# A change to a kernel

A Trainium2 kernel in raw Bass. Each change is traced through the code before it is run; then its result is given, and at the end why.

## The inputs

From the reference program:

~~~python
D_MODEL = 1024
BATCH = 1
SEQ = 256
DEPTH = 2
GMLP_GROUPS = 8
GMLP_GROUP_DIM = 64
GMLP_WIDTH = GMLP_GROUPS * GMLP_GROUP_DIM
CHUNK = 128
MLA_HEADS = 8
QK_NOPE_DIM = 64
QK_ROPE_DIM = 32
V_HEAD_DIM = 64
Q_LORA_RANK = 384
KV_LORA_RANK = 256
QK_HEAD_DIM = QK_NOPE_DIM + QK_ROPE_DIM
MLA_WIDTH = MLA_HEADS * V_HEAD_DIM
ROPE_THETA = 10000.0
Q_BLOCK = 128
IN_SPLITS = (
    GMLP_WIDTH,
    2 * GMLP_WIDTH,
    2 * GMLP_WIDTH + Q_LORA_RANK,
    2 * GMLP_WIDTH + Q_LORA_RANK + KV_LORA_RANK,
    2 * GMLP_WIDTH + Q_LORA_RANK + KV_LORA_RANK + QK_ROPE_DIM,
    2 * GMLP_WIDTH + Q_LORA_RANK + KV_LORA_RANK + QK_ROPE_DIM + D_MODEL,
)
IN_TOTAL = 2 * GMLP_WIDTH + Q_LORA_RANK + KV_LORA_RANK + QK_ROPE_DIM + 2 * D_MODEL
DENSE_FF = 2752
N_EXPERTS = 8
TOP_K = 2
EXPERT_FF = 3584
MOE_BLOCK = 128
N_DENSE = (DEPTH + 1) // 2
N_MOE = DEPTH // 2
EPS = 1e-6
kernel_name = "hybrid_gmlp_mla_moe_block"
_drawn_inputs = setup_inputs
def setup_inputs(seed: int = 0) -> dict:
    key = jax.random.key(seed)
    ks = iter(jax.random.split(key, 32))
    L, D = DEPTH, D_MODEL
    def nrm(shape, scale):
        return jax.random.normal(next(ks), shape, jnp.float32) * scale
    return {
        "x": nrm((BATCH, SEQ, D), 1.0),
        "c": nrm((BATCH, D), 1.0),
        "positions": jnp.broadcast_to(jnp.arange(SEQ, dtype=jnp.int32)[None, :], (BATCH, SEQ)),
        "ada_w": nrm((L, D, 6 * D), D ** -0.5),
        "ada_b": nrm((L, 6 * D), 0.02),
        "norm_mix_pre": 1.0 + nrm((L, D), 0.05),
        "norm_mix_post": 1.0 + nrm((L, D), 0.05),
        "norm_ffn_pre": 1.0 + nrm((L, D), 0.05),
        "norm_ffn_post": 1.0 + nrm((L, D), 0.05),
        "w_in": nrm((L, D, IN_TOTAL), D ** -0.5),
        "gmlp_ln_g": 1.0 + nrm((L, GMLP_WIDTH), 0.05),
        "gmlp_ln_b": nrm((L, GMLP_WIDTH), 0.02),
        "gmlp_ws": nrm((L, GMLP_GROUPS, CHUNK, CHUNK), CHUNK ** -0.5),
        "gmlp_bs": 1.0 + nrm((L, GMLP_GROUPS, CHUNK), 0.02),
        "mla_q_norm": 1.0 + nrm((L, Q_LORA_RANK), 0.05),
        "mla_w_uq": nrm((L, Q_LORA_RANK, MLA_HEADS * QK_HEAD_DIM), Q_LORA_RANK ** -0.5),
        "mla_kv_norm": 1.0 + nrm((L, KV_LORA_RANK), 0.05),
        "mla_w_ukv": nrm((L, KV_LORA_RANK, MLA_HEADS * (QK_NOPE_DIM + V_HEAD_DIM)), KV_LORA_RANK ** -0.5),
        "w_branch_a": nrm((L, GMLP_WIDTH, D), GMLP_WIDTH ** -0.5),
        "w_branch_b": nrm((L, MLA_WIDTH, D), MLA_WIDTH ** -0.5),
        "w_out": nrm((L, D, D), D ** -0.5),
        "ffn_w_gate": nrm((N_DENSE, D, DENSE_FF), D ** -0.5),
        "ffn_w_up": nrm((N_DENSE, D, DENSE_FF), D ** -0.5),
        "ffn_w_down": nrm((N_DENSE, DENSE_FF, D), DENSE_FF ** -0.5),
        "moe_router": nrm((N_MOE, D, N_EXPERTS), D ** -0.5),
        "moe_router_bias": nrm((N_MOE, N_EXPERTS), 0.01),
        "moe_w1": nrm((N_MOE, N_EXPERTS, D, EXPERT_FF), D ** -0.5),
        "moe_w3": nrm((N_MOE, N_EXPERTS, D, EXPERT_FF), D ** -0.5),
        "moe_w2": nrm((N_MOE, N_EXPERTS, EXPERT_FF, D), EXPERT_FF ** -0.5),
    }
def setup_inputs(seed=0):
    import zlib
    import numpy as np
    out = dict(_drawn_inputs(seed))
    spreads = {}
    factors = {'mla_q_norm': 5.888, 'gmlp_ln_b': 2.67}
    for name, (base, spread) in spreads.items():
        noise = np.random.default_rng([zlib.crc32(name.encode()), seed]).standard_normal(out[name].shape)
        drawn = base * np.exp(spread * noise) if base else spread * noise
        out[name] = __import__('jax').numpy.asarray(drawn.astype(out[name].dtype))
    for name, factor in factors.items():
        out[name] = (out[name] * factor).astype(out[name].dtype)
    return out
~~~

## The kernel

This version passes the check below. Parts that the changes do not touch are left out, as marked.

~~~python
import itertools
from contextlib import ExitStack
import numpy as np
import concourse.bass as bass
from concourse import mybir
P = 128
D = 1024
SEQ = 256
T = SEQ // P
K = D // P
L = 2
GROUPS, GDIM = 8, 64
# ... lines 13 to 23 left out
FF_TILES = [(g, c) for g, w in enumerate(FF_SIZES) for c in range((w + P - 1) // P)]
# ... lines 25 to 31 left out
GRP = 512
NG = FF_EXP // GRP
SPARE = 4
ITEMS = EXPERTS + SPARE
CH = 2048
# ... lines 37 to 70 left out
UNIT_AT = {u: i for i, u in enumerate(UNIT_ORDER)}
def mixer_chunks(l):
# ... lines 73 to 83 left out
    for name in GATE_ORDER:
        out.append((name, "w_" + name[:2], (l, int(name[2])), CH))
    out += [(f"wo{j}", "w_o", (l, j), CH) for j in range(4)]
    return [((f"m{l}." + n), t, i, e) for n, t, i, e in out]
def ffn_chunks():
    out = []
    for j, w in enumerate(FF_SIZES):
        at = FF_SIZES[:j].count(w)
        for kind in ("fg", "fu"):
# ... lines 93 to 97 left out
CHUNK = {name: s for s, (name, _, _, _) in enumerate(WEIGHTS)}
# ... lines 99 to 106 left out
def stream():
    out = [("first", 0, k) for k in range(K)]
    for s in range(PLAIN, NW):
        for a, (_, _, at) in enumerate(ADA_AT):
            if s in at:
                out.append(("ada", a, at.index(s)))
        out.append(("w", s, 0))
    return out
STREAM = stream()
RAW_OF = {(kind, n, q): r for r, (kind, n, q) in enumerate(STREAM)}
# ... lines 117 to 123 left out
def raw_ring():
    out, free, fills, last = [], [(0, slot) for slot in FIRST_PLACES], [0] * PLACES, [None] * PLACES
    turn = {slot: k for k, slot in enumerate(FIRST_PLACES)}
# ... lines 127 to 129 left out
    def take(r, slot, full):
        free.append((r + (1 if r < NR and STREAM[r][0] != "w" else HELD), slot))
        out.append((slot, full, fills[full], last[slot]))
        last[slot] = r
    for r in range(NR + ITEMS * PER_ITEM):
# ... lines 135 to 137 left out
        for z in range(2 if in_pair(r) else 1):
            if c + z in JOINS:
                free.append((-1, JOINS[c + z]))
# ... lines 141 to 154 left out
LAST_IN = [max(r for r, (s, *_) in enumerate(RING) if s == slot) for slot in range(PLACES)]
GATES = [(l, v) for l, v in ADA if v in (G_M, G_F)]
def spot(kind, g, half=1):
    if kind == "w2":
        c = 6 * (g + 1) + 4 + half
    else:
        c = 6 * g + (0 if kind == "w1" else 2) + half
    return c if c < 4 else c - 2
def item_order():
    out = []
    for g in range(NG):
        out += [(spot(kind, g, h), kind, g, h) for kind in ("w1", "w3") for h in range(2)]
        if g:
            out += [(spot("w2", g - 1, h), "w2", g - 1, h) for h in range(2)]
    return out
LAST = [(PER_ITEM - 2 + h, "w2", NG - 1, h) for h in range(2)]
# ... lines 171 to 174 left out
UNITS_ALL = EXPERTS * NG
SMALL_ITEMS = (0,) + tuple(range(LARGE, EXPERTS))
# ... lines 177 to 179 left out
def units():
    out, at = [], [0, 0]
    for n in range(UNITS_ALL):
        small = n in SMALL_AT
        item, g = divmod(at[small], NG)
        out.append(((SMALL_ITEMS if small else LARGE_ITEMS)[item], g))
        at[small] += 1
    return out
UNITS = units()
FIRST = {i: UNITS.index((i, 0)) for i in range(EXPERTS)}
FINAL = {i: UNITS.index((i, NG - 1)) for i in range(EXPERTS)}
END = EXPERTS - 1
SMALL = [i in SMALL_ITEMS for i, _ in UNITS]
N_LARGE = [SMALL[:n].count(False) for n in range(UNITS_ALL + 1)]
N_SMALL = [SMALL[:n].count(True) for n in range(UNITS_ALL + 1)]
PREPS = (0, 1, 5, 2, 6, 3, 7, 4)
PREP_OF = {i: p for p, i in enumerate(PREPS)}
PREP_AT = {i: (n, n + 1, n + 2, n + 3) for i, n in {1: 2, 5: 5, 2: 10, 6: 18, 3: 23, 7: 30, 4: 35}.items()}
SELECT_AT, ROWS_AT = ({at[z]: i for i, at in PREP_AT.items()} for z in range(2))
TURN_AT = {at[2 + h]: (i, h) for i, at in PREP_AT.items() for h in range(2)}
FINISH = sorted((i for i in range(EXPERTS) if i != END), key=FINAL.get)
FINISHED = {i: f + 1 for f, i in enumerate(FINISH)}
FINISH_AT = {FINAL[i] + 2: i for i in FINISH}
CLEAR_AT = PREP_AT[END][1] + 1
ROWS_OUT = {}
for _n in range(UNITS_ALL):
    if _n in FINISH_AT:
        ROWS_OUT[FINISH_AT[_n]] = 16 * (len(ROWS_OUT) + 1)
    if _n == CLEAR_AT:
        ROWS_OUT[END] = 16 * (len(ROWS_OUT) + 1)
ALL_ROWS = max(ROWS_OUT.values())
def same_kind_before(order, i):
# ... lines 212 to 221 stand in the diff
SPLIT_CHUNKS = [c for c in range(ITEMS * PER_ITEM) if c not in PLAIN_CHUNKS]
SPLIT_NO = {c: z for z, c in enumerate(SPLIT_CHUNKS)}
Y_BANK = (3, 5)
X_FIRST = (4, 7, 4, 7)
X_BANK = (1, 3)
CQ_BANK, KR_BANK, V_BANK, U_BANK = (0, 5), (1, 6), (2, 3), (4, 7)
FG_BANK, FU_BANK = (0, 1), (2, 7)
R_BANK = (0, 5)
GATHER_BANK = (7, 6, 1, 2)
QT_BANK, KT_BANK = (1, 2, 3, 4), (5, 6, 0, 1)
S_BANK = {0: 2, 2: 3, 3: 4, 1: 5, 4: 0, 5: 1}
PT_BANK = {0: 2, 2: 3, 3: 4, 1: 5, 4: 4, 5: 5}
BR_BANK = (0, 1, 2, 4)
GATE_BANK = {("a", 0): (6, 7), ("b", 0): (3, 7), ("a", 1): (6, 4), ("b", 1): (3, 7)}
MERGED_BANK = ((4, 6), (0, 7))
AB_BANK = ((5, 0), (1, 2))
def build(nc, A, out):
    with ExitStack() as ctx:
        def sb(name, shape, dt=f32):
            return ctx.enter_context(nc.sbuf_tensor(name, shape, dt))
        def sem(name):
            return ctx.enter_context(nc.semaphore(name))
        def place():
            return -(-nc.sbuf_base // 32) * 32
# ... lines 246 to 252 left out
        r3 = sb("r3", [P, T * D])
# ... lines 254 to 259 left out
        gate_m = sb("gate_m", [P, D])
# ... lines 261 to 272 left out
        before = sb("before", [P, P])
# ... lines 274 to 302 left out
        ps = ctx.enter_context(nc.psum_tensor("ps", [P, 8, 512], f32))
# ... lines 304 to 312 left out
        k_tok = r4[:, 0:T * HEADS * QKD].rearrange("p (t h d) -> p t h d", t=T, h=HEADS)
        pT = r3[:, 0:4 * 512].rearrange("p (u s) -> p u s", u=4)
        lat = r4[:, 0:T * LATC * P].rearrange("p (t d) -> p t d", t=T)
        S = r4[:, :].rearrange("p (u s) -> p u s", u=4)
        v_tok = r5[:, :].rearrange("p (t d) -> p t d", t=T)
        qT = r6[0:QKD, 0:HEADS * SEQ].rearrange("p (h s) -> p h s", h=HEADS)
        kT = r6[0:QKD, HEADS * SEQ:2 * HEADS * SEQ].rearrange("p (h s) -> p h s", h=HEADS)
        ln_g, ln_b = r6[:, HEADS * SEQ:HEADS * SEQ + GW], r6[:, HEADS * SEQ + GW:HEADS * SEQ + 2 * GW]
        merged = r6[:, HEADS * SEQ:2 * HEADS * SEQ].rearrange("p (t d) -> p t d", t=T)
        y_exp = r6[:, 0:T * D].rearrange("p (t d) -> p t d", t=T)
        xn = r6[:, T * D:2 * T * D].rearrange("p (t d) -> p t d", t=T)
        o_sb = xn
        x_rows = cbc
        ws = r7[:, :].rearrange("p (g t) -> p g t", g=GROUPS)
        gate_f = r7
        c_row = r7[0:1, :]
        x_scaled = r7[:, :].rearrange("p (t d) -> p t d", t=T)
        early = [r4[:, 320:320 + 2 * (QR + KVR + ROPE)], r3[:, 0:2 * GW], r6[:, 0:1344], r3[:, 1024:1024 + 2 * GW],
                 r6[:, 1344:2688], r5[:, 0:2 * GW], r6[:, 2688:4032], gate_m[:, 0:2 * GW]]
        diag = r4[:, 4 * 512 - T * P:].rearrange("p (t s) -> p t s", t=T)
        slots_i, eidx_i = r4[:, 0:P].bitcast(i32), r4[:, P:P + EXPERTS].bitcast(i32)
        tok_i = r4[:, P + EXPERTS:P + EXPERTS + T].bitcast(i32)
        ang = r4[:, 2 * P:2 * P + T * HALF].rearrange("p (t d) -> p t d", t=T)
        hs = [(r2 if g == NG - 1 else r3)[:, at:at + GRP] for g in range(NG)
# ... lines 337 to 342 stand in the diff
        y_rows = {False: r5[:, :], True: gate_m[:, 0:GRP]}
        no_rows = r3[:, 1536:1536 + GRP]
        half_rows_y = rows_y.rearrange("r (q d) -> (r q) d", q=2)
        E = EXPERTS
        def routing_tiles():
            at = [0]
            def tile(*shape):
                n = int(np.prod(shape))
                v = r4[:, 1024 + at[0]:1024 + at[0] + n]
                at[0] += n
                return v.rearrange("p (a b) -> p a b", a=shape[0]) if len(shape) == 2 else (
                    v.rearrange("p (a b c) -> p a b c", a=shape[0], b=shape[1]) if len(shape) == 3 else v)
            ex, sel, lg, rank = tile(T, E), tile(T, E), tile(T, E), tile(T, E)
            wra, wrb = tile(K, E), tile(K, E)
            at[0] += K * E
            bw, base = tile(E), tile(E)
            cmp, eq = tile(T, E, E), tile(T, E, E)
            second, ov, orank, ee, one, w3 = tile(1), tile(E), tile(E), tile(E, E), tile(SPARE, E), tile(T, SPARE, E)
            which = ee[:, 0:SPARE, :]
            info_f = tile(ITEMS + 1)
            slot_x, gate_x, over = tile(T, E), tile(T, E), tile(T, E)
            cnt, order, capx, perm = tile(E), tile(E), tile(E), tile(E, E)
            which_choice, choice_tab = tile(T, E, E), tile(T, E)
            return (ex, sel, lg, rank, wra, wrb, bw, base, cmp, eq, second, ov, orank, ee, one, w3, which, info_f, slot_x, gate_x,
# ... lines 367 to 372 left out
        def hT_small(n):
            return b_whole[0][:, 6:8, 0:P] if n == UNITS_ALL - 1 else b_whole[0][:, 4:6, 0:P]
# ... lines 375 to 429 left out
        used = sem("used")
# ... lines 431 to 455 left out
        m_gt, m_gtc, m_silu, m_hb, m_t, m_hh, m_h = (sem(n) for n in ("m_gt", "m_gtc", "m_silu", "m_hb", "m_t", "m_hh", "m_h"))
# ... lines 457 to 463 left out
        m_sm = sem("m_sm")
# ... lines 465 to 471 left out
        def _(sp):
# ... lines 473 to 499 left out
            for r, (kind, n, q) in enumerate(STREAM):
# ... lines 501 to 508 left out
                if kind == "first":
                    src, e = A["w_first"][q], CH
                elif kind == "ada":
                    l, v = ADA[n]
                    src, e = A["w_ada"][l, v, q], CH
                else:
                    _, t, (a, b), e = WEIGHTS[n]
                    src = A[t][a, b]
                sp.dma_start(raw_of(r, e), src).then_inc(raw_full[RING[r][0]], 16)
                if kind == "first":
                    early_load(q)
            def moe_load(r, kind, e, g, half):
                paired = in_pair(r)
                if paired and half:
                    return
                at = slice(0, 2 * CH) if paired else slice(half * CH, (half + 1) * CH)
                slot_free(r)
                if paired:
                    slot_free(r + 1)
                src = A["moe_" + kind]
                src = src[e, g, :, at] if isinstance(e, int) else \
                    src[bass.ds(e, 1), g, :, at].rearrange("e p n -> p (e n)")
                sp.dma_start(pair_of(r) if paired else raw_of(r), src).then_inc(raw_full[RING[r][1]], 16)
            expert = {0: 0}
            def unit_loads(n, kinds):
                for kind in kinds:
                    i, g = UNITS[n]
                    for half in range(2):
                        moe_load(NR + unit_chunk(n, kind, half), kind, expert[i], g, half)
# ... lines 538 to 551 stand in the diff
                    at = slice(half * 512, (half + 1) * 512)
                    sp.dma_start(out[0, t * P:(t + 1) * P, at], o_sb[:, t, at]).then_inc(out_done, 16)
            sp.wait_ge(route_ready, 1)
            spare = sp.value_load(info[0:1, ITEMS:ITEMS + 1], min_val=0, max_val=SPARE)
            store(0)
            with sp.If(spare > 0):
                for i in range(EXPERTS, ITEMS):
                    with sp.If(spare > i - EXPERTS):
                        item_loads(i, sp.value_load(info[0:1, i:i + 1], min_val=0, max_val=EXPERTS - 1))
                store(1)
                sp.wait_ge(out_done, 128)
            sp.wait_ge(out_done, 64)
        @block.gpsimd
        def _(pool):
            def load_ws(l):
                pool.dma_start(r7[:, :], A["ws"][l]).then_inc(ws_in, 16)
            def load_ln(l):
                pool.dma_start(ln_g, A["ln_g"][l:l + 1].to_broadcast([P, GW])).then_inc(ln_in, 16)
                pool.dma_start(ln_b, A["ln_b"][l:l + 1].to_broadcast([P, GW])).then_inc(ln_in, 16)
            def spread_gate(g, dst, s):
                pool.wait_ge(gv_ready, g + 1)
                pool.dma_start(gate_rows[g], gv[:, g, :]).then_inc(gate_out, 16)
                pool.wait_ge(gate_out, 16 * (g + 1))
                pool.dma_start(dst[:, :], gate_rows[g:g + 1].rearrange("o p k -> o (p k)").to_broadcast([P, D])).then_inc(s, 16)
            def mask_ws(l):
# ... lines 577 to 627 left out
            for dst, quarter in ((cosT, 0.25), (sinT, 0.0)):
# ... lines 629 to 632 left out
                for c, src in ((C1, ang[:, :, :]), (C2, r), (C3, r)):
                    link(pool.tensor_scalar(turn, dst[:, :, :], -c, None, ALU.mult))
                    link(pool.tensor_tensor(r, src, turn, ALU.add))
# ... lines 636 to 644 left out
            spread_gate(0, gate_m, gate_m_in)
# ... lines 646 to 648 left out
            spread_gate(2, gate_m, gate_m_in)
# ... lines 650 to 658 left out
            (ex, sel, lg, rank, wra, wrb, bw, base, cmp, eq, second, ov, orank, ee, one, w3, which, info_f, slot_x, gate_x,
# ... lines 660 to 696 left out
            for n in range(UNITS_ALL):
# ... lines 698 to 709 left out
            for t in range(T):
                for c, dst in enumerate((y_exp[:, t, :], y_second[t][:, :])):
# ... lines 712 to 716 left out
        def _(act):
# ... lines 718 to 731 left out
            def moe_hi(*chunks):
                for c in chunks:
                    if c in SPLIT_NO:
                        r, s = NR + c, split_at(c)
                        wait_full(act, r)
                        act.wait_ge(used, split_used(s - NHIGH))
                        act.activation(high_of(s), raw_of(r), ACT.Copy).then_inc(hi_done, 1)
            def item_hi(i, lo_c, hi_c):
                moe_hi(*range(i * PER_ITEM + lo_c, i * PER_ITEM + hi_c))
# ... lines 741 to 754 left out
            def square_half(src, half, acc):
                act.activation(scratch_m[:, half, :], src, ACT.Square, scale=D ** -0.5, accum_out=acc[:, half:half + 1]).then_inc(sq_done, 1)
# ... lines 757 to 806 left out
            for half in range(2):
                act.wait_ge(c_full, half + 1)
                act.activation(cbc[:, half * 512:(half + 1) * 512], ps[:, V_BANK[half], :], ACT.Silu).then_inc(cact_ready, 1)
# ... lines 810 to 931 left out
            def ffn():
# ... lines 933 to 941 left out
                for j, w in enumerate(FF_SIZES):
# ... lines 943 to 947 left out
                    for t in range(T):
                        act.activation(ff_rows(j, t), ps[:, FG_BANK[t], 0:w], ACT.Silu).then_inc(silu_done, 1)
# ... lines 950 to 983 left out
                act.wait_ge(m_gath, 2 * p + h + 1)
                owner = {6: 0, 7: 5}.get(i)
                if owner is not None:
                    act.wait_ge(used, NW + last_up_chunk(owner) + 1)
                elif small:
                    wait_emptied(act, LAST_IN[HIDDEN_AT])
                if not small and i > 1:
                    act.wait_ge(m_x, 2 * (i - 1))
                for kk in range(4):
                    k = 4 * h + kk
                    m = act.activation(x_small(i)[:, k, :] if small else x_staged[:, k, :],
                                       ps[:, 3, kk * P:kk * P + (HALF_CAP if small else P)], ACT.Identity,
                                       scale=AB[:, 3, 0, k:k + 1], bias=AB[:, 3, 1, k:k + 1])
                m.then_inc(m_xf, 1)
            def rows_hi(i, h):
                act.wait_ge(m_xf, 2 * PREP_OF[i] + h - 1)
                owner = {3: 1, 4: 2}.get(i)
                if owner is not None:
                    act.wait_ge(used, NW + last_up_chunk(owner) + 1)
                else:
                    act.wait_ge(used, NW + max(LAST_IN[TURNED_AT:]) - NR + 1)
                k = slice(4 * h, 4 * h + 4)
                act.activation(x_pair(i)[0][:, k, :], x_staged[:, k, :], ACT.Copy).then_inc(m_xh, 1)
            def hidden_hi(n):
# ... lines 1008 to 1014 stand in the diff
            def weighted_y(i):
                small, before_ = i in SMALL_ITEMS, same_kind_before(FINISH, i)
                act.wait_ge(used, NW + unit_chunk(FINAL[i], "w2", 1) + 1)
                if before_ is not None:
                    act.wait_ge(rows_out, ROWS_OUT[before_])
                if small:
                    act.activation(y_rows[True], ps[:, 6, :], ACT.Identity, scale=held[:, i, 2:3]).then_inc(m_yc, 1)
                else:
                    act.activation(y_rows[False].rearrange("p (c s) -> p c s", c=2), ps[:, 4:6, :], ACT.Identity,
                                   scale=held[:, i, 2:3]).then_inc(m_yc, 1)
            def up_done(n, kind):
                act.wait_ge(used, NW + unit_chunk(n, kind, 1) + 1)
            def unit(n):
                i, g = UNITS[n]
                b = max(6 * n - 2, 0)
                if n:
                    moe_hi(b + 2)
                else:
                    moe_hi(3, 4)
                if n in FINISH_AT:
                    weighted_y(FINISH_AT[n])
# ... lines 1036 to 1049 stand in the diff
                if n in TURN_AT:
                    rows_scaled(*TURN_AT[n])
                moe_hi(after if n else 5)
                if n in TURN_AT and TURN_AT[n][0] in LARGE_ITEMS:
                    rows_hi(*TURN_AT[n])
                if n == UNITS_ALL - 1:
                    small_turned(n)
                if n:
                    moe_hi(after + 1)
            def spare_x(i, h):
                act.wait_ge(m_xf, i * 2 + h - 1)
                act.activation(hTh[:, 4 * h:4 * h + 4, 0:P],
                               r3[:, 512 * h:512 * h + 512].rearrange("p (k s) -> p k s", k=4), ACT.Copy).then_inc(m_xh, 1)
            def spare_hidden_hi(i, g):
                act.wait_ge(m_t, i * NG + g + 1)
                act.activation(bTh[:, hslots(g), 0:P], ps[:, 6, :].rearrange("p (c s) -> p c s", c=4), ACT.Copy).then_inc(m_hh, 1)
            def spare_item(i):
                for h in range(2):
                    spare_x(i, h)
                item_hi(i, 0, 2)
                at = [2]
                def upto_c(c):
                    item_hi(i, at[0], c + 1)
                    at[0] = max(at[0], c + 1)
                for g in range(NG):
                    c = spot("w1", g)
                    upto_c(min(c + 2, PER_ITEM - 1))
                    act.wait_ge(used, i * PER_ITEM + (NW + c + 1))
                    act.activation(hs[g], ps[:, g % 2, :], ACT.Silu).then_inc(m_silu, 1)
# ... lines 1079 to 1101 left out
            for n in range(UNITS_ALL):
# ... lines 1103 to 1123 left out
        def _(dve):
# ... lines 1125 to 1189 left out
            def upto(name, ahead=2):
                while done[0] < min(CHUNK[name] + ahead + 1, NW):
                    s = done[0]
                    for a, (_, _, at) in enumerate(ADA_AT):
# ... lines 1194 to 1203 left out
            def mean_square(src, scratch, at, width):
                return dve.scalar_tensor_tensor(scratch, src, 1.0 / width, src, ALU.mult, ALU.mult, accum_out=ms[:, at:at + 1])
# ... lines 1206 to 1313 left out
            def mixer(l):
# ... lines 1315 to 1446 left out
                if l == 0:
                    turnover(0, "m0.wo3", gate_m, gate_m_in, 0)
            def ffn():
# ... lines 1450 to 1456 left out
                for j, w in enumerate(FF_SIZES):
# ... lines 1458 to 1472 left out
            (ex, sel, lg, rank, wra, wrb, bw, base, cmp, eq, second, ov, orank, ee, one, w3, which, info_f, slot_x, gate_x,
# ... lines 1474 to 1501 left out
            mixed(2, 0, "m1.wo3", gate_m)
# ... lines 1503 to 1507 left out
            mixed(2, 1, "m1.wo3", gate_m)
# ... lines 1509 to 1566 left out
            def spare_experts():
# ... lines 1568 to 1571 left out
                for t in range(T):
                    m = dve.scalar_tensor_tensor(w3[:, t], over[:, t, :].unsqueeze(1).to_broadcast([P, SPARE, E]), 1.0 - HALF_CAP,
                                                 one, ALU.add, ALU.mult)
                link(m)
                for t in range(T):
                    m = dve.scalar_tensor_tensor(w3[:, t, 1, 0:1], second, -float(P), w3[:, t, 1, 0:1], ALU.mult, ALU.add)
                link(m)
            def spare_tables():
                link(dve.reduce_sum(pos_tab[:, :, E:ITEMS], w3, AX))
                link(dve.tensor_scalar(pos_tab[:, :, E:ITEMS], pos_tab[:, :, E:ITEMS], -1.0, None, ALU.add))
                for t in range(T):
                    m = dve.tensor_tensor(w3[:, t], gate_x[:, t, :].unsqueeze(1).to_broadcast([P, SPARE, E]), one, ALU.mult)
                link(m)
                link(dve.reduce_sum(gate_tab[:, :, E:ITEMS], w3, AX))
# ... lines 1586 to 1631 left out
                for kk in range(4):
                    k = 4 * h + kk
                    m = dve.tensor_scalar(r3[:, k * P:(k + 1) * P], ps[:, 6 if h else 7, kk * P:(kk + 1) * P],
                                          AB[:, 3, 0, k:k + 1], AB[:, 3, 1, k:k + 1], ALU.mult, ALU.add)
                m.then_inc(m_xf, 1)
            def rows_lo(i, h):
                dve.wait_ge(m_xh, 2 * (i - 1) + h + 1)
                k = slice(4 * h, 4 * h + 4)
                high, low = x_pair(i)
                dve.tensor_tensor(low[:, k, :], x_staged[:, k, :], high[:, k, :].bitcast(f32), ALU.subtract).then_inc(m_x, 1)
            def spare_x(i, h):
                dve.wait_ge(m_xh, 2 * len(LARGE_ITEMS) + 2 * (i - EXPERTS) + h + 1)
                dve.tensor_tensor(hTl[:, 4 * h:4 * h + 4, 0:P], r3[:, 512 * h:512 * h + 512].rearrange("p (k s) -> p k s", k=4),
                                  hTh[:, 4 * h:4 * h + 4, 0:P].bitcast(f32), ALU.subtract).then_inc(m_x, 1)
            def hidden(n):
                dve.wait_ge(m_silu, n + 1)
                dve.wait_ge(used, NW + unit_chunk(n, "w3", 1) + 1)
                dve.tensor_tensor(h_large, h_large, ps[:, 1, :], ALU.mult).then_inc(m_hb, 1)
            def hidden_lo(n):
                dve.wait_ge(m_hh, N_LARGE[n + 1])
                if N_LARGE[n] == 0:
                    wait_emptied(dve, LAST_IN[HIDDEN_AT])
                dve.tensor_tensor(bTl[:, 0:4, 0:P], ps[:, 2, :].rearrange("p (c s) -> p c s", c=4),
                                  bTh[:, 0:4, 0:P].bitcast(f32), ALU.subtract).then_inc(m_h, 1)
# ... lines 1656 to 1662 stand in the diff
                dve.wait_ge(used, i * PER_ITEM + (NW + spot("w3", g) + 1))
                dve.tensor_tensor(a, a, ps[:, 2 + g % 2, :], ALU.mult).then_inc(m_hb, 1)
            def spare_hidden_lo(i, g):
                dve.wait_ge(m_hh, N_LARGE[UNITS_ALL] + (i - EXPERTS) * NG + g + 1)
                dve.tensor_tensor(bTl[:, hslots(g), 0:P], ps[:, 6, :].rearrange("p (c s) -> p c s", c=4),
                                  bTh[:, hslots(g), 0:P].bitcast(f32), ALU.subtract).then_inc(m_h, 1)
            def add_y(i, q, bank=7):
                ya = y_exp[:, q // 2, (q % 2) * 512:(q % 2 + 1) * 512]
                if q == 0 and i >= EXPERTS:
                    dve.wait_ge(m_acc, (i - (EXPERTS - 1)) * 4)
                dve.wait_ge(m_sc, (i - (EXPERTS - 1)) * 4 + q + 1)
                dve.tensor_tensor(ya, ya, ps[:, bank, :], ALU.add).then_inc(m_acc, 1)
            def written_rows():
                for t in range(T):
                    m = dve.tensor_scalar(lg[:, t, :], over[:, t, :], HALF_CAP - 0.5, None, ALU.is_lt)
                link(m)
                for t in range(T):
                    for c in range(K_TOP):
                        at = slice(K_TOP * t + c, K_TOP * t + c + 1)
                        link(dve.scalar_tensor_tensor(ex[:, t, :], rank[:, t, :], float(c), lg[:, t, :], ALU.is_equal, ALU.mult,
                                                      accum_out=there[:, at]))
                        m = dve.tensor_scalar(place_of[:, at], vals[:, t, 0:1], float((c - K_TOP) * SEQ), None, ALU.add)
                link(m)
                for j in range(T * K_TOP):
# ... lines 1687 to 1689 left out
            TABLES = {0: expert_ranks, 44: overflow, 45: spare_ranks, 46: spare_experts, 47: spare_tables, 48: written_rows}
            def first_x():
                for h in range(2):
                    dve.wait_ge(m_gath, h + 1)
                    for k in (4 * h, 4 * h + 1):
                        m = dve.tensor_scalar(x_small(0)[:, k, :], ps[:, GATHER_BANK[k // 2], (k % 2) * P:(k % 2) * P + HALF_CAP],
                                              AB[:, 3, 0, k:k + 1], AB[:, 3, 1, k:k + 1], ALU.mult, ALU.add)
                    m.then_inc(x0_dve, 1)
                counted()
                link(dve.tensor_copy(pg[:, :], slot_x[:, :, 0]))
                dve.wait_ge(small_ready, 2)
                for t in range(T):
                    m = one_hot(t, 1.0, True, 512)
                m.then_inc(first_hot, 1)
                gates()
                dve.tensor_scalar(vals[:, :, 3], rank[:, :, 0], float(SEQ), None, ALU.mult)
                dve.tensor_copy(vals[:, :, 2], gate_x[:, :, 0]).then_inc(v_loop, 1)
                dve.wait_ge(v_loop, 1)
            def unit(n):
                i, g = UNITS[n]
                b = max(6 * n - 2, 0)
                after = b + 6 if n else 4
                if n:
                    moe_lo(b + 2)
# ... lines 1714 to 1728 stand in the diff
                if n in TURN_AT and TURN_AT[n][0] in LARGE_ITEMS:
                    rows_lo(*TURN_AT[n])
                if n in SELECT_AT:
                    select(SELECT_AT[n])
            def spare_item(i):
                dve.wait_ge(m_gt, i - (EXPERTS - 1))
                spare_select(i)
                for h in range(2):
                    spare_gathered(i, h)
                    spare_x(i, h)
                item_lo(i, 0, 2)
                at = [2]
                def upto_c(c):
                    item_lo(i, at[0], c + 1)
                    at[0] = max(at[0], c + 1)
                for g in range(NG):
                    upto_c(spot("w1", g) + 2)
                    if g:
                        spare_hidden_lo(i, g - 1)
                    upto_c(spot("w3", g) + 2)
                    spare_hidden(i, g)
                upto_c(PER_ITEM - 2)
                spare_hidden_lo(i, NG - 1)
                upto_c(PER_ITEM - 1)
# ... lines 1753 to 1772 left out
            for n in range(UNITS_ALL):
# ... lines 1774 to 1806 left out
        def _(pe):
# ... lines 1808 to 1895 left out
            def mixer(l):
# ... lines 1897 to 1990 left out
                def scores(u):
                    t, heads = (0, range(4 * u, 4 * u + 4)) if u < 2 else (1, (2 * u - 4, 2 * u - 3))
                    keys = (t + 1) * P
                    for n, h in enumerate(heads):
# ... lines 1995 to 2190 left out
            def count(bank, dst, tiles):
                for n, (lhs, t) in enumerate(tiles):
# ... lines 2193 to 2268 left out
            def small_up(n, kind):
                i, g = UNITS[n]
                for half in range(2):
                    if kind == "w1" and g == 0 and i:
                        pe.wait_ge(m_xf, 2 * PREP_OF[i] + half - 1)
                    w = whole_part(unit_chunk(n, kind, half))
                    for kk in range(4):
                        k = 4 * half + kk
                        if kind == "w1" and n == 0 and k % 2 == 0:
                            pe.wait_ge(x0_act if k % 4 else x0_dve, half + 1)
                        m = beside(0 if kind == "w1" else 1, GRP // 2, x_small(i)[:, k, :], w, kk * GRP, k == 0, k == K - 1)
                    m.then_inc(used, 1)
            def unit_up(n, kind):
                i, g = UNITS[n]
                if SMALL[n]:
                    return small_up(n, kind)
                xh, xl = x_pair(i)
                bank = 0 if kind == "w1" else 1
                for half in range(2):
                    if kind == "w1" and g == 0:
                        pe.wait_ge(m_x, 2 * (i - 1) + half + 1)
                    wh, wl = moe_part(unit_chunk(n, kind, half))
                    for kk in range(4):
                        k = 4 * half + kk
                        w = slice(kk * GRP, (kk + 1) * GRP)
                        m = three(ps[:, bank, :], xh[:, k, :], xl[:, k, :], wh[:, w], wl[:, w], k == 0, k == K - 1)
                    m.then_inc(used, 1)
            def unit_turn(n):
                if SMALL[n]:
# ... lines 2298 to 2304 stand in the diff
            def unit_down(n, turn_next=False):
                i, g = UNITS[n]
                small = SMALL[n]
                if g == 0:
                    before_ = same_kind_before(FINISH + [END], i)
                    if before_ is not None:
                        pe.wait_ge(m_yc, FINISHED[before_])
                    elif not small:
                        pe.wait_ge(idx_ready, 3)
                pe.wait_ge(m_h, n + 1)
                if small:
                    for half in range(2):
                        w = whole_part(unit_chunk(n, "w2", half))
                        for cc in range(2):
                            m = beside(6, GRP, hT_small(n)[:, cc, half * HALF_CAP:(half + 1) * HALF_CAP], w, cc * D,
                                       g == 0 and half == 0 and cc == 0, g == NG - 1 and half == 1 and cc == 1)
                        m.then_inc(used, 1)
                        if turn_next and half == 0:
                            unit_turn(n + 1)
                    return
                for half in range(2):
                    wh, wl = moe_part(unit_chunk(n, "w2", half))
                    for cc, q in itertools.product(range(2), range(2)):
                        c = 2 * half + cc
                        w = slice(cc * D + q * 512, cc * D + (q + 1) * 512)
                        first, final = g == 0 and c == 0, g == NG - 1 and c == 3
                        m = three(ps[:, 4 + q, :], bTh[:, c, 0:P], bTl[:, c, 0:P], wh[:, w], wl[:, w], first, final)
                    m.then_inc(used, 1)
                    if turn_next and half == 0:
# ... lines 2334 to 2342 stand in the diff
                    slot_rows(0)
                if n in ROWS_AT:
                    slot_rows(ROWS_AT[n])
                if n in TURN_AT:
                    turn_rows(*TURN_AT[n])
                if (i, g) == (END, 3):
                    pe.wait_ge(m_xf, 2 * EXPERTS - 2)
# ... lines 2350 to 2355 stand in the diff
                if n:
                    unit_down(n - 1, turn_next=n == UNITS_ALL - 1)
            def spare_item(i):
                def up(kind, g):
                    for half in range(2):
                        if kind == "w1" and g == 0:
                            pe.wait_ge(m_x, 2 * len(LARGE_ITEMS) + 2 * (i - EXPERTS) + half + 1)
                        wh, wl = part(i, spot(kind, g, half))
                        for kk in range(4):
                            k = 4 * half + kk
                            w = slice(kk * GRP, (kk + 1) * GRP)
                            m = three(ps[:, (0 if kind == "w1" else 2) + g % 2, :], hTh[:, k, 0:P], hTl[:, k, 0:P],
                                      wh[:, w], wl[:, w], k == 0, k == K - 1)
                        m.then_inc(used, 1)
                pe.wait_ge(m_pos, i + 1)
                pe.wait_ge(m_acc, (i - (EXPERTS - 1)) * 4)
                gather(i, 0)
                gather(i, 1, 6)
                for g in range(NG):
                    up("w1", g)
                    if g:
                        spare_turn(i, g - 1)
                    if g == 3:
                        for t in range(T):
                            m = pe.transpose(ps[:, 7, t * P:(t + 1) * P], r4[:, 256 + t * P:256 + (t + 1) * P], ident[:, :])
                        m.then_inc(m_gt, 1)
                    up("w3", g)
                    if g:
                        spare_down(i, g - 1, turn_next=g == NG - 1)
            def spare_turn(i, g):
                pe.wait_ge(m_hb, N_LARGE[UNITS_ALL] + (i - EXPERTS) * NG + g + 1)
# ... lines 2387 to 2389 left out
            def spare_down(i, g, turn_next=False, last=False):
                pe.wait_ge(m_h, i * NG + g + 1)
                for half in range(2):
                    wh, wl = part(i, PER_ITEM - 2 + half if g == NG - 1 else spot("w2", g, half))
# ... lines 2394 to 2427 left out
            for n in range(UNITS_ALL):
                unit(n)
            unit_down(UNITS_ALL - 1)
# ... lines 2431 to 2451 left out
def lay_out(i):
# ... lines 2453 to 2469 left out
    up = lambda w: np.ascontiguousarray(
        w[0].reshape(EXPERTS, 2, 4, P, NG, GRP).transpose(0, 4, 3, 1, 2, 5)).reshape(EXPERTS, NG, P, 2 * CH)
# ... lines 2472 to 2506 left out
~~~

## The check

Each version is built for the chip and then run in the instruction-level simulator with its race detector on. The run must end, and the outputs must be finite and agree with the reference within bounds. A version can fail by a data race, a semaphore race, a deadlock, NaN or inf, wrong values, a read of memory that it has not written, or a refusal by the build. The simulator fills memory that was never written with NaN and refuses most reads of bytes that still belong to an earlier tile.

## Change 1, to the kernel above

~~~diff
--- before.py
+++ after.py
@@ -212,10 +212,24 @@
     j = order.index(i)
     kin = [o for o in order[:j] if (o in SMALL_ITEMS) == (i in SMALL_ITEMS)]
     return kin[-1] if kin else None
+DEFER_FROM = 9
+DEFER = [DEFER_FROM <= n < UNITS_ALL - 1 and SMALL[n] and not SMALL[n - 1] and not SMALL[n + 1] for n in range(UNITS_ALL)]
+AFTER_DEFER = [n > 0 and DEFER[n - 1] for n in range(UNITS_ALL)]
+def product_order():
+    out = []
+    for n in range(UNITS_ALL):
+        if not AFTER_DEFER[n]:
+            out.append((n, "w1"))
+        out.append((n, "w3"))
+        if DEFER[n]:
+            out.append((n + 1, "w1"))
+        if n:
+            out.append((n - 1, "w2"))
+    return out + [(UNITS_ALL - 1, "w2")]
+PRODUCTS = product_order()
+CHUNK_AT = {product: 2 * z for z, product in enumerate(PRODUCTS)}
 def unit_chunk(n, kind, half):
-    if kind == "w2":
-        n += 1
-    return max(6 * n - 2, 0) + {"w1": 0, "w3": 2, "w2": 4 if n < UNITS_ALL else 0}[kind] + half
+    return CHUNK_AT[n, kind] + half
 def last_up_chunk(i):
     return unit_chunk(FINAL[i], "w3", 1)
 PLAIN_CHUNKS = {unit_chunk(n, kind, half) for n in range(UNITS_ALL) if SMALL[n] for kind in ("w1", "w3", "w2") for half in range(2)}
@@ -337,6 +351,9 @@
               for at in [0 if g == NG - 1 else 1024 + GRP * (g % 2)]]
         h_large = r3[:, 1024:1024 + GRP]
         h_small = r3[:, 1024:1024 + GRP // 2]
+        h_beside = gate_m[:, GRP:GRP + GRP // 2]
+        def small_h(n):
+            return h_beside if DEFER[n] else h_small
         slots_s = r4[:, 768:768 + P]
         y_second = (cbc, gate_m)
         x_staged = r3[:, 0:K * P].rearrange("p (k s) -> p k s", k=K)
@@ -538,14 +555,12 @@
             def item_loads(i, e):
                 for c, kind, g, half in item_order() + LAST:
                     moe_load(NR + i * PER_ITEM + c, kind, e, g, half)
-            for n, (i, g) in enumerate(UNITS):
-                if g == 0 and i:
+            for n, kind in PRODUCTS:
+                i, g = UNITS[n]
+                if g == 0 and i and kind == "w1":
                     sp.wait_ge(experts_ready, 1)
                     expert[i] = sp.value_load(info[0:1, i:i + 1], min_val=0, max_val=EXPERTS - 1)
-                unit_loads(n, ("w1", "w3"))
-                if n:
-                    unit_loads(n - 1, ("w2",))
-            unit_loads(UNITS_ALL - 1, ("w2",))
+                unit_loads(n, (kind,))
             def store(n):
                 for i, (t, half) in enumerate(((1, 0), (1, 1), (0, 0), (0, 1))):
                     sp.wait_ge(o_done, 4 * n + i + 1)
@@ -1008,7 +1023,7 @@
                 act.wait_ge(m_t, n + 1)
                 act.activation(bTh[:, 0:4, 0:P], ps[:, 2, :].rearrange("p (c s) -> p c s", c=4), ACT.Copy).then_inc(m_hh, 1)
             def small_silu(n):
-                act.activation(h_small, ps[:, 0, 0:GRP // 2], ACT.Silu).then_inc(m_silu, 1)
+                act.activation(small_h(n), ps[:, 0, 0:GRP // 2], ACT.Silu).then_inc(m_silu, 1)
             def small_turned(n):
                 act.wait_ge(m_t, n + 1)
                 act.activation(hT_small(n), ps[:, 2, 0:GRP // 2].rearrange("p (c s) -> p c s", c=2), ACT.Copy).then_inc(m_h, 1)
@@ -1036,14 +1051,18 @@
                 if n:
                     moe_hi(b + 3)
                     moe_hi(b + 4)
-                    (small_turned if SMALL[n - 1] else hidden_hi)(n - 1)
-                    moe_hi(b + 5)
+                    if not DEFER[n]:
+                        (small_turned if SMALL[n - 1] else hidden_hi)(n - 1)
+                        moe_hi(b + 5)
                 after = b + 6 if n else 4
                 up_done(n, "w1")
                 if SMALL[n]:
                     small_silu(n)
                 else:
                     act.activation(h_large, ps[:, 0, :], ACT.Silu).then_inc(m_silu, 1)
+                if DEFER[n]:
+                    moe_hi(b + 5)
+                    hidden_hi(n - 1)
                 if (i, g) == (END, 3):
                     act.wait_ge(m_gt, 1)
                     act.activation(r4[:, 512:512 + SEQ], ps[:, 3, 0:SEQ], ACT.Copy).then_inc(m_gtc, 1)
@@ -1656,7 +1675,7 @@
             def small_hidden(n):
                 dve.wait_ge(m_silu, n + 1)
                 dve.wait_ge(used, NW + unit_chunk(n, "w3", 1) + 1)
-                dve.tensor_tensor(h_small, h_small, ps[:, 1, 0:GRP // 2], ALU.mult).then_inc(m_sm, 1)
+                dve.tensor_tensor(small_h(n), small_h(n), ps[:, 1, 0:GRP // 2], ALU.mult).then_inc(m_sm, 1)
             def spare_hidden(i, g):
                 a = hs[g]
                 dve.wait_ge(m_silu, i * NG + g + 1)
@@ -1714,15 +1733,19 @@
                 moe_lo(b + 3)
                 if n:
                     moe_lo(b + 4)
-                    if not SMALL[n - 1]:
+                    if not SMALL[n - 1] and not DEFER[n]:
                         hidden_lo(n - 1)
                     moe_lo(b + 5)
+                if DEFER[n]:
+                    small_hidden(n)
+                    hidden_lo(n - 1)
                 if n == 1:
                     rows(0)
                 if n in ROWS_AT:
                     rows(ROWS_AT[n])
                 moe_lo(after)
-                (small_hidden if SMALL[n] else hidden)(n)
+                if not DEFER[n]:
+                    (small_hidden if SMALL[n] else hidden)(n)
                 moe_lo(after + 1)
                 if n in TABLES:
                     TABLES[n]()
@@ -2298,7 +2321,7 @@
                     pe.wait_ge(m_sm, N_SMALL[n + 1])
                 else:
                     pe.wait_ge(m_hb, N_LARGE[n + 1])
-                src = h_small if SMALL[n] else h_large
+                src = small_h(n) if SMALL[n] else h_large
                 for c in range(2 if SMALL[n] else 4):
                     m = pe.transpose(ps[:, 2, c * P:(c + 1) * P], src[:, c * P:(c + 1) * P], ident[:, :])
                 m.then_inc(m_t, 1)
@@ -2334,9 +2357,15 @@
                         unit_turn(n + 1)
             def unit(n):
                 i, g = UNITS[n]
-                if n:
+                if n and not AFTER_DEFER[n]:
                     pe.wait_ge(m_silu, n)
-                unit_up(n, "w1")
+                if AFTER_DEFER[n]:
+                    unit_down(n - 2)
+                else:
+                    unit_up(n, "w1")
+                if DEFER[n]:
+                    pe.wait_ge(m_hb, N_LARGE[n])
+                    unit_up(n, "w3")
                 if n:
                     unit_turn(n - 1)
                 if n == 1:
@@ -2350,6 +2379,10 @@
                     for t in range(T):
                         m = pe.transpose(ps[:, 3, t * P:(t + 1) * P], r4[:, 256 + t * P:256 + (t + 1) * P], ident[:, :])
                     m.then_inc(m_gt, 1)
+                if DEFER[n]:
+                    pe.wait_ge(m_silu, n + 1)
+                    unit_up(n + 1, "w1")
+                    return
                 unit_up(n, "w3")
                 if n == 1:
                     pe.wait_ge(ov_ready, 1)
~~~

### Trace

1. Hunks, in order.
- Top level: adds `DEFER`, `AFTER_DEFER`, `product_order`; `unit_chunk` becomes a table lookup. This feeds `PLAIN_CHUNKS`, `SPLIT_CHUNKS` and the `used` thresholds built on `unit_chunk`.
- Views: `h_beside = gate_m[:, 512:768]`, with `small_h(n)` choosing between it and `h_small`.
- SP: loads follow `PRODUCTS`; the expert register is read at `w1`, g == 0.
- ACT: `small_silu` writes `small_h(n)`. In a deferred unit SiLU and chunk b+5 precede `hidden_hi(n-1)`. Touches bank 0, bank 2, bTh, `m_silu`, `m_hh`.
- DVE: `small_hidden` uses `small_h(n)`. In a deferred unit it and `hidden_lo(n-1)` follow chunk b+5. Touches banks 1 and 2, `m_sm`, `m_h`.
- PE: `unit_turn` source; deferred order w1(n), wait `m_hb`, w3(n), turn(n-1), wait `m_silu`, w1(n+1), return. The next unit starts with `unit_down(n-1)`, written `unit_down(n-2)` there.

2. Chunk numbers. Unit 0 gives w1 = 0 and w3 = 2; unit 1 starts at 4 = 6·1-2. For a deferred n with b = 6n-2: w1(n) = b, w3(n) = b+2, w1(n+1) = b+4, w2(n-1) = b+6, w3(n+1) = b+8, w2(n) = b+10. Unit n+2 starts at b+12 = 6(n+2)-2, so numbering realigns. The last products end at 56·6 = 336 chunks, which equals 8·PER_ITEM with PER_ITEM = 42, so spare items keep their base. All starts remain even, so halves are adjacent as before.

3. Does PE consume in that order? PE unit(n) runs w1(n), w3(n), turn(n-1), w1(n+1), and returns. Unit(n+1) runs `unit_down(n-1)`, turn(n), w3(n+1), `unit_down(n)`. This is the table's order, two `used` increments per product. `DEFER[n]` demands large neighbours, so n+1 cannot itself be deferred and n-1 cannot be either. The returned-over lines are `unit_up(n, "w3")`, already issued above, the `n == 1` block and `unit_down(n-1)`; n ≥ 9 makes the `n == 1` block irrelevant, and `unit_down(n-1)` is issued at the start of unit n+1.

4. Bank 0: can w1(n+1) overwrite what SiLU(n) reads? The line `pe.wait_ge(m_silu, n + 1)` counts units 0 to n, and ACT runs silu(n) after `up_done(n, "w1")`, which w1(n) already satisfied. Unit n+2 has its usual wait for n+2. Closed.

5. Bank 1: w3(n) now precedes turn(n-1), whose `m_hb` wait used to protect it. The added `pe.wait_ge(m_hb, N_LARGE[n])` includes hidden(n-1), since n-1 is large. w3(n+1) comes after turn(n), which waits `m_sm` at N_SMALL[n+1], so small_hidden(n) has finished reading. Safe both ways.

6. Bank 2: turn(n-1) follows `unit_down(n-2)` from unit n-1, which waited for the readers of turn(n-2). Turn(n) follows `unit_down(n-1)`, which waits `m_h` ≥ n, hence hidden_lo(n-1), itself after hidden_hi(n-1) through `m_hh`.

7. Could `m_h` be met by the wrong increment, as ACT and DVE both raise it? small_turned(n) waits `m_t` ≥ n+1, raised by turn(n), which PE issues only after `m_h` ≥ n. Thus hidden_lo(n-1) always increments first. Both `m_hh` and `m_silu` stay single-engine and ordered.

8. The h buffers. Without the new view silu(n) would overwrite h_large before turn(n-1) read it. It now writes `gate_m[:, 512:768]`, while `y_rows[True]` holds `gate_m[:, 0:512]`: disjoint. silu(n+1) writes h_large after w1(n+1), which PE issues after turn(n-1), and after small_turned(n). A later deferred silu waits on its own w1, far beyond the earlier turn. The first read of h_beside, small_hidden(n), waits `m_silu` ≥ n+1, so the bytes are written. All three users call `small_h(n)`. Operands are fp32 SBUF, with one PSUM input for the DVE product.

9. Who else holds gate_m? Its last printed gate read is `mixed(2, 1, "m1.wo3", gate_m)`, on DVE before the unit loop; unit 9's SiLU depends on many DVE results after it. `y_second` refills gate_m after Pool's loop. The last deferred n precedes a large unit, so the last large item's `weighted_y` at FINAL+2 waits for a `used` value beyond turn(n). Whether Pool waits for ALL_ROWS there is in lines left out.

10. bTh and bTl: hidden_hi(n-1) waits `m_t` ≥ n, after `unit_down(n-2)` on PE. hidden_hi(n+1) waits for turn(n+1) in unit n+2, after `unit_down(n-1)`. hT_small uses slots 4:6, refilled only after the previous small down. No overlap.

11. Deadlock in a deferred unit. ACT: chunk b+4 (needs an older high buffer), silu(n) after w1(n), b+5, hidden_hi(n-1) after turn(n-1), then b+6 and b+7. DVE: lo of b+4 and b+5, small_hidden(n), hidden_lo(n-1), then b+6 and b+7. PE's w3(n) needs hidden(n-1), issued in DVE unit n-1. PE's w1(n+1) needs silu(n) and both splits of b+4, b+5, all issued ahead. Even with NHIGH = 2, chunk b+6 waits only for b+4 used, which needs nothing later on ACT. In unit n+1, chunk b+8 would wait for w2(n-1) used, whose operands were all produced in unit n. No cycle. NHIGH, HELD and JOINS are left out.

12. `weighted_y` for FINAL = n-1 sits at ACT unit n+1, where w2(n-1) is now PE's first product; its inputs come from ACT and DVE unit n. The g == 0 waits on `m_yc` concern weighted_y calls at or before unit n for `unit_down(n-1)`. No circular wait appears.

13. Early w1(n+1) for a new large item: it waits `m_x` by half, from rows_lo in DVE at TURN_AT. Turn_rows is issued earlier in PE unit n, so even a turn in that same unit would be satisfied. SP reads the expert at w1, before w3 and w2.

14. Moving small_hidden ahead of `rows(...)` drops the implied order through `m_sm` between DVE's rows read and PE's next unit. The next user of that path is turn_rows; the exact waits are left out. Other PE work in unit n+1 uses banks 1, 2, 4, 5, 6.

15. Weighing: no printed fault was found. The riskiest new access is w3(n) into bank 1 before turn(n-1), closed by `pe.wait_ge(m_hb, N_LARGE[n])`; h_beside is closed by its column range. Residual risk is a race or ring stall in omitted lines. The forecast is a pass.

Verdict before the run: it passes the check (chance of passing: 78 in 100).

### Result

The version passed the check.

## Why change 1 passed

A near version failed with a data race:

~~~text
RaceCondition: Single-core race (core 0)
WRITE(r3) without proper synchronization with prior op READ(r3) which is PE instruction #2946, but this WRITE is only synchronized with PE instructions through #2929.
Prior Instruction I-10296 :  PE Matmult wait:S[m_hb]>=2 out=[dt.float32@ps_set+1024:[[4096, 128], [1, 128]]] in=[dt.float32@ident_set:[[128, 128], [1, 128]], dt.float32@r3_set+1024:[[2048, 128], [1, 128]]] start_tensor_calc=True stop_tensor_calc=True is_transpose=True tile_size=(128, 128) tile_position=(0, 0) 
[cut]
~~~

From that version to this one:

~~~diff
--- before.py
+++ after.py
@@ -352,4 +352,7 @@
         h_large = r3[:, 1024:1024 + GRP]
         h_small = r3[:, 1024:1024 + GRP // 2]
+        h_beside = gate_m[:, GRP:GRP + GRP // 2]
+        def small_h(n):
+            return h_beside if DEFER[n] else h_small
         slots_s = r4[:, 768:768 + P]
         y_second = (cbc, gate_m)
@@ -1021,5 +1024,5 @@
                 act.activation(bTh[:, 0:4, 0:P], ps[:, 2, :].rearrange("p (c s) -> p c s", c=4), ACT.Copy).then_inc(m_hh, 1)
             def small_silu(n):
-                act.activation(h_small, ps[:, 0, 0:GRP // 2], ACT.Silu).then_inc(m_silu, 1)
+                act.activation(small_h(n), ps[:, 0, 0:GRP // 2], ACT.Silu).then_inc(m_silu, 1)
             def small_turned(n):
                 act.wait_ge(m_t, n + 1)
@@ -1673,5 +1676,5 @@
                 dve.wait_ge(m_silu, n + 1)
                 dve.wait_ge(used, NW + unit_chunk(n, "w3", 1) + 1)
-                dve.tensor_tensor(h_small, h_small, ps[:, 1, 0:GRP // 2], ALU.mult).then_inc(m_sm, 1)
+                dve.tensor_tensor(small_h(n), small_h(n), ps[:, 1, 0:GRP // 2], ALU.mult).then_inc(m_sm, 1)
             def spare_hidden(i, g):
                 a = hs[g]
@@ -2319,5 +2322,5 @@
                 else:
                     pe.wait_ge(m_hb, N_LARGE[n + 1])
-                src = h_small if SMALL[n] else h_large
+                src = small_h(n) if SMALL[n] else h_large
                 for c in range(2 if SMALL[n] else 4):
                     m = pe.transpose(ps[:, 2, c * P:(c + 1) * P], src[:, c * P:(c + 1) * P], ident[:, :])
~~~

The easiest break was the hidden buffer. In a deferred small unit n, ACT runs `small_silu(n)` before `hidden_hi(n-1)`. The wait inside `hidden_hi`, `act.wait_ge(m_t, n + 1)`, had placed the next SiLU write behind the transposes of the previous large unit. PE issues `unit_turn(n-1)` after w1(n), as it did before the change, and now after w3(n) too, so `up_done(n, "w1")` alone proves nothing about that turn.

The near version still wrote `h_small`, `r3[:, 1024:1280]`, inside `h_large`, `r3[:, 1024:1536]`. Its message names a PE transpose that waits on `m_hb` >= 2 and reads 128 columns at `r3_set+1024`. That is the first block of a large `unit_turn`. A later write of r3 was ordered only through PE #2929, not #2946. The writer is cut off; it is likely the ACT SiLU.

`h_beside = gate_m[:, GRP:GRP + GRP // 2]` removes the overlap. SiLU, `small_hidden` and `unit_turn` all take it through `small_h(n)`. It occupies columns 512 to 767, beside `y_rows[True]` at 0 to 511.

Bank 1 is kept by `pe.wait_ge(m_hb, N_LARGE[n])` before the early w3. Bank 0 is kept by `pe.wait_ge(m_silu, n + 1)` before w1(n+1). The deciding rule comes from the message: a write needs synchronization that covers the earlier read on another engine.

The trace in hindsight. Step 8 decided it: it named the overwrite of `h_large` that the near version met, and closed it by the disjoint `gate_m` columns. Recounted: 56·6 = 336 = 8·42, and unit n+2 starts at b+12. Step 13's "even a turn in that same unit would be satisfied" is unproved: ACT runs `moe_hi(after)` before `rows_hi`, so it depends on the left-out ring depth. Steps 9, 11 and 14 also rested on left-out lines (Pool's wait before refilling `gate_m`, NHIGH, the row waits). The pass settles these doubts for this build in the simulator; nothing here was run on a chip.

To carry over. When a change moves an engine's write ahead of a wait on another engine's reads, check whether that wait also guarded the buffer written, and if so that the write now goes to bytes disjoint from those still being read (in PSUM, to another bank or quadrant), or that another wait ahead of it covers those reads.
